# A change to a kernel

A Trainium2 kernel in Tile for eight cores. Each change is traced through the code before it is run; then its result is given, and at the end why.

## The inputs

From the reference program:

~~~python
D_MODEL = 1024
BATCH = 1
SEQ = 1024
DEPTH = 2
DEC_BATCH = 1
DEC_SEQ = 1024
PAST_LEN = 128
HEAD_DIM = 64
A_HEADS = 8
B_HEADS = 8
B_KV_HEADS = 2
A_WIDTH = A_HEADS * HEAD_DIM
B_WIDTH = B_HEADS * HEAD_DIM
B_KV_WIDTH = B_KV_HEADS * HEAD_DIM
MIX_WIDTH = A_WIDTH + B_WIDTH
ATTN_IN = 3 * A_WIDTH + B_WIDTH + 2 * B_KV_WIDTH + MIX_WIDTH
DILATED_PATTERNS = ((128, 1), (512, 4), (2048, 16))
ROPE_THETA = 500000.0
ROPE_DIM = HEAD_DIM // 4
AXIAL_THETA = 10000.0
GRID_W = 64
Q_BLOCK = 128
POOL_WINDOWS = (2, 4, 8, 16)
POOL_GROUPS = 4
POOL_WIDTH = D_MODEL
POOL_GROUP_DIM = POOL_WIDTH // POOL_GROUPS
NORM_EPS = 1e-6
NEG_INF = -1e30
kernel_name = 'hybrid_dilated_axial_pool_encoder'
_drawn_inputs = setup_float32
def setup_float32(seed: int = 0) -> dict:
    key = jax.random.key(0)
    ks = jax.random.split(key, 20)
    n_attn = (DEPTH + 1) // 2
    n_pool = DEPTH // 2
    f32 = jnp.float32
    nrm = lambda k, shp: jax.random.normal(k, shp, f32)
    return {
        'x_prompt': nrm(ks[0], (BATCH, SEQ, D_MODEL)),
        'x_sample': nrm(ks[1], (DEC_BATCH, DEC_SEQ, D_MODEL)),
        'c_prompt': nrm(ks[2], (BATCH, D_MODEL)),
        'c_sample': nrm(ks[3], (DEC_BATCH, D_MODEL)),
        'ada_w': nrm(ks[4], (DEPTH, D_MODEL, 3 * D_MODEL)) * (0.3 * D_MODEL ** -0.5),
        'ada_b': nrm(ks[5], (DEPTH, 3 * D_MODEL)) * 0.01,
        'pre_norm': 1.0 + 0.05 * nrm(ks[6], (DEPTH, D_MODEL)),
        'post_norm': 1.0 + 0.05 * nrm(ks[7], (DEPTH, D_MODEL)),
        'attn_w_in': nrm(ks[8], (n_attn, D_MODEL, ATTN_IN)) * D_MODEL ** -0.5,
        'attn_q_norm': 1.0 + 0.05 * nrm(ks[9], (n_attn, HEAD_DIM)),
        'attn_k_norm': 1.0 + 0.05 * nrm(ks[10], (n_attn, HEAD_DIM)),
        'attn_w_out': nrm(ks[11], (n_attn, MIX_WIDTH, D_MODEL)) * MIX_WIDTH ** -0.5,
        'pool_w_in': nrm(ks[12], (n_pool, D_MODEL, 2 * POOL_WIDTH)) * D_MODEL ** -0.5,
        'pool_w_grp': nrm(ks[13], (n_pool, POOL_GROUPS, POOL_GROUP_DIM, POOL_GROUP_DIM)) * POOL_GROUP_DIM ** -0.5,
        'pool_scale': 1.0 + 0.1 * nrm(ks[14], (n_pool, POOL_WIDTH)),
        'pool_w_out': nrm(ks[15], (n_pool, POOL_WIDTH, D_MODEL)) * POOL_WIDTH ** -0.5,
    }
def setup_float32(seed=0):
    import zlib
    import numpy as np
    out = dict(_drawn_inputs(seed))
    spreads = {}
    factors = {'ada_b': 3.244,
     'pre_norm': 3.012,
     'post_norm': 4.116,
     'attn_q_norm': 8.0,
     'attn_k_norm': 8.0,
     'pool_scale': 3.119}
    for name, (base, spread) in spreads.items():
        noise = np.random.default_rng([zlib.crc32(name.encode()), seed]).standard_normal(out[name].shape)
        drawn = base * np.exp(spread * noise) if base else spread * noise
        out[name] = __import__('jax').numpy.asarray(drawn.astype(out[name].dtype))
    for name, factor in factors.items():
        out[name] = (out[name] * factor).astype(out[name].dtype)
    return out
def setup_inputs():
    return {k: jnp.asarray(v).astype(jnp.bfloat16) for k, v in setup_float32(0).items()}
~~~

## The kernel

This version passes the check below.

~~~python
import contextlib
import numpy as np
import concourse.bass as bass
from concourse import mybir
from concourse.replica_groups import get_cc_xor_peer_info
F32 = mybir.dt.float32
BF = mybir.dt.bfloat16
H16 = mybir.dt.float16
ACT = mybir.ActivationFunctionType
ALU = mybir.AluOpType
AX = mybir.AxisListType
ET = mybir.EngineType
GROUPS = [list(range(8))]
MESH = ("core_a", "core_b", "hbm")
NT = 144
LNEXP = "natural_log_exp_and_others"
def input_shard_spec():
    return {"ada_w": (None, None, MESH), "ada_b": (None, MESH)}
def _bf(a):
    import ml_dtypes
    return np.ascontiguousarray(a.astype(ml_dtypes.bfloat16))
def _h(a):
    return np.ascontiguousarray(a.astype(np.float16))
def _tables():
    t = np.arange(1024, dtype=np.float64)
    T = {}
    inv = 500000.0 ** (-np.arange(0, 16, 2) / 16.0)
    ang = t[None, :] * inv[:, None]
    c = np.ones((64, 1024))
    s = np.zeros((64, 1024))
    c[0:8] = np.cos(ang)
    c[8:16] = np.cos(ang)
    s[0:8] = np.sin(ang)
    s[8:16] = -np.sin(ang)
    pa = np.zeros((128, 128))
    for h in (0, 64):
        for i in range(8):
            pa[h + i + 8, h + i] = 1
            pa[h + i, h + i + 8] = 1
    T["cA"] = _h(np.concatenate([c, c]))
    T["sA"] = _h(np.concatenate([s, s]))
    inv = 10000.0 ** (-np.arange(0, 32, 2) / 32.0)
    row = np.floor(t / 64)
    col = t % 64
    c = np.zeros((64, 1024))
    s = np.zeros((64, 1024))
    pb = np.zeros((64, 64))
    for o, pos in ((0, row), (32, col)):
        ang = pos[None, :] * inv[:, None]
        c[o:o + 16] = np.cos(ang)
        c[o + 16:o + 32] = np.cos(ang)
        s[o:o + 16] = -np.sin(ang)
        s[o + 16:o + 32] = np.sin(ang)
        for i in range(16):
            pb[o + i + 16, o + i] = 1
            pb[o + i, o + i + 16] = 1
    T["cB"] = _h(np.concatenate([c, c]))
    T["sB"] = _h(np.concatenate([s, s]))
    e64 = np.eye(64)
    z = np.zeros((64, 64))
    pbd = np.block([[pb, z], [z, pb]])
    dup_i = np.zeros((128, 128))
    dup_i[0:64] = np.concatenate([e64, e64], 1)
    dup_p = np.zeros((128, 128))
    dup_p[0:64] = np.concatenate([pb, pb], 1)
    on = np.kron(np.eye(2), np.ones((64, 64))) / 64.0
    ond = np.zeros((128, 128))
    ond[0:64] = 1 / 64.0
    ident = np.eye(128)
    onesH = np.zeros((128, 64))
    onesH[:, 0:16] = 1
    onesH[:, 48:64] = 1
    T["mh"] = _h(np.concatenate([ident, pa, pbd, dup_i, dup_p, on, ond, np.ones((128, 128)), onesH], 1))
    T["mb"] = _bf(np.concatenate([ident, ident * (-1.0 / 64)], 1))
    p = np.arange(128)[:, None]
    cc = np.arange(256)[None, :]
    nat = (cc - p >= 0) & (cc - p <= 128)
    NEG = -60000.0
    mult = []
    for b in range(2):
        d = 128 * b + p - cc
        mult.append((np.abs(d) <= 64).astype(int) + (d % 4 == 0))
    mult = np.stack(mult, 1)
    lg = np.where(mult == 0, NEG, np.where(mult == 2, np.log(2.0), 0.0))
    mx = np.where(mult == 0, NEG, 0.0)
    nm = np.where(nat, 0.0, NEG)
    T["mk"] = _h(np.concatenate([nm, lg.reshape(128, 512), mx.reshape(128, 512)], 1))
    T["mn"] = _bf(np.tile(np.where(nat, 3e38, 0.0), (1, 2)))
    pc = np.zeros((8, 128, 530))
    for r in range(8):
        tt = 128 * r + np.arange(128)
        for g, w in enumerate((1, 2, 4, 8)):
            cnt = np.clip(tt + w, 0, 1024) - np.clip(tt - w, 0, 1024)
            pc[r, :, 128 * g:128 * g + 128] = 1.0 / cnt
        m = np.ones(16)
        if r == 0:
            m[0:8] = 0
        if r == 7:
            m[8:16] = 0
        pc[r, :, 512:528] = m
        pc[r, :, 528] = 1.0 - r // 4
        pc[r, :, 529] = r // 4
    T["pc"] = _h(pc)
    return T
def kernel(tc, ins, outs):
    nc = tc.nc
    T = {k: nc.inline_tensor(v, name="tb_" + k) for k, v in _tables().items()}
    es = contextlib.ExitStack()
    with es:
        es.enter_context(nc.allow_non_contiguous_dma("small vectors"))
        es.enter_context(nc.allow_low_precision("fp16/bf16 operands"))
        es.enter_context(tc.manual_schedule(engines={ET.PE, ET.Activation, ET.DVE, ET.SP}))
        _body(tc, nc, T, ins, outs, es)
def _body(tc, nc, T, ins, outs, es):
    W = es.enter_context(tc.sbuf_pool(name="w", bufs=1))
    PS = es.enter_context(tc.psum_pool(name="ps", bufs=1))
    E = es.enter_context(tc.sbuf_pool(name="early", bufs=1))
    S1 = es.enter_context(tc.sbuf_pool(name="scr", bufs=2))
    mm, act, vec = nc.tensor.matmul, nc.scalar.activation, nc.vector
    def po(name):
        return [PS.tile([128, 512], F32, name=f"{name}_{hf}", tag="o", bufs=4) for hf in range(2)]
    def pst(name, shape=(128, 512), dt=F32):
        return PS.tile(list(shape), dt, name=name, tag="st", bufs=2)
    def pmx(name, shape=(128, 512), dt=F32):
        return PS.tile(list(shape), dt, name=name, tag="mx", bufs=2)
    QB, KV, QA, KA, VA, GA, GB = range(7)
    cT = W.tile([128, 2, 8], BF, name="cT")
    for q, k in enumerate(("c_prompt", "c_sample")):
        nc.sync.dma_start(out=cT[:, q, :], in_=ins[k][0].rearrange("(p k) -> p k", k=8))
    adaw = [E.tile([128, 8, 384], BF, name="adaw0", tag="big3"), W.tile([128, 8, 384], BF, name="adaw1", tag="aw")]
    nc.sync.dma_start(out=adaw[0][:], in_=ins["ada_w"][0].rearrange("(p k) n -> p k n", k=8))
    mh = W.tile([128, 8 * 128 + 64], H16, name="mh")
    mb = W.tile([128, 256], BF, name="mb")
    xb = E.tile([128, 8, 1024], BF, name="xb", tag="big0")
    win = W.tile([128, 8, 7, 128], BF, name="win")
    wsrc = ins["attn_w_in"][0].rearrange("(k p) n -> p k n", p=128)
    x0 = [W.tile([128, 1024], BF, name=f"x0_{s}") for s in range(2)]
    rope = W.tile([128, 4, 1024], H16, name="rope")
    adab = W.tile([128, 2, 3], BF, name="adab")
    vecs = W.tile([128, 5, 8], BF, name="vecs")
    gn = W.tile([128, 2], BF, name="gn")
    pc = W.tile([128, 530], H16, name="pc")
    VEC = (("pre_norm", 0), ("pre_norm", 1), ("post_norm", 0), ("post_norm", 1), ("pool_scale", 0))
    def lvec(eng, i):
        k, l = VEC[i]
        eng.dma_start(out=vecs[:, i, :], in_=ins[k][l].rearrange("(k p) -> p k", p=128))
    nc.scalar.dma_start(out=adab[:, 0, :], in_=ins["ada_b"][0].rearrange("(c p) -> p c", p=128))
    nc.scalar.dma_start(out=mh[:, 0:128], in_=T["mh"][:, 0:128])
    for arm in tc.SwitchCoreId([ET.SP], n=128):
        r = arm.logical % 8
        src = (ins["x_prompt"] if r < 4 else ins["x_sample"])[0].rearrange("(i p) n -> p i n", p=128)
        for q in range(4):
            nc.sync.dma_start(out=xb[:, 2 * q:2 * q + 2, :], in_=src[:, 2 * q:2 * q + 2, :])
        nc.sync.dma_start(out=pc[:, 512:530], in_=T["pc"][r, :, 512:530])
    lvec(nc.sync, 0)
    ident = mh[:, 0:128]
    permA, permB = mh[:, 128:256], mh[:, 256:384]
    onesB, ones = mh[:, 640:768], mh[:, 896:1024]
    identb, nident = mb[:, 0:128], mb[:, 128:256]
    small = W.tile([128, 64], F32, name="small")
    mhalf = small[:, 0:8]
    nc.gpsimd.memset(small[:, 0:8], -0.5)
    epst = small[:, 8:9]
    vec.memset(epst, 1e-6)
    A = es2 = None
    es2 = contextlib.ExitStack()
    A = es2.enter_context(tc.sbuf_pool(name="attn", bufs=1))
    S2 = es2.enter_context(tc.sbuf_pool(name="scr2", bufs=2))
    SP_ = es2.enter_context(tc.sbuf_pool(name="p", bufs=6))
    late = []
    def aug(nm, val, eng):
        t = A.tile([128, 1024], H16, name=nm)
        def f():
            eng.memset(t[64:128, :], 0.0)
            if val:
                eng.memset(t[64:65, :], val)
        if eng is vec:
            f()
        else:
            late.append(f)
        return t
    kBa = aug("kBa", 64.0, vec)
    qBa = [aug(f"qBa{h}", 0.0, vec) for h in range(2)]
    kAa = [aug(f"kAa{h}", 64.0, nc.gpsimd) for h in range(2)]
    qAa = [aug(f"qAa{h}", 0.0, nc.gpsimd) for h in range(2)]
    mzB = A.tile([128, 2, 8, 65], BF, name="mzB")
    nc.gpsimd.memset(mzB[:], 0.0)
    mzA = A.tile([128, 2, 16, 65], BF, name="mzA")
    mxp = A.tile([128, 2, 8, 2], F32, name="mxp")
    vnA = [A.tile([128, 8, 128], BF, name=f"vnA{h}") for h in range(2)]
    vcA = [A.tile([128, 8, 128], BF, name=f"vcA{h}") for h in range(2)]
    vB = [A.tile([128, 8, 128], BF, name=f"vB{h}") for h in range(2)]
    y = [A.tile([128, 8, 128], BF, name=f"y{g}") for g in range(2)]
    ya = [W.tile([128, 8, 128], BF, name=f"ya{g}") for g in range(2)]
    scs = W.tile([128, 2, 8], F32, name="scs")
    tnh = W.tile([128, 2, 8], F32, name="tnh")
    act(tnh[:], cT[:], ACT.Tanh, scale=0.5)
    nc.scalar.preload_act_table_set(LNEXP)
    vec.scalar_tensor_tensor(out=scs[:], in0=tnh[:], scalar=1.0, in1=cT[:], op0=ALU.add, op1=ALU.mult)
    scf = W.tile([128, 8, 2], H16, name="scf")
    vec.tensor_scalar(out=scf[:].rearrange("p k s -> p s k"), in0=scs[:], scalar1=0.5, scalar2=None, op0=ALU.mult)
    modl = [W.tile([128, 3, 2], F32, name=f"modl{l}") for l in range(2)]
    moda = [W.tile([128, 8, 3, 2], F32, name=f"moda{l}") for l in range(2)]
    def ada_mm(l, pm, ct):
        for k in range(8):
            mm(pm[:, ct, :], lhsT=adaw[l][:, k, 128 * ct:128 * ct + 128], rhs=scf[:, k, :], start=(k == 0), stop=(k == 7))
    def ada_send(l, pm):
        vec.tensor_tensor(out=modl[l][:], in0=pm[:], in1=adab[:, l, :].unsqueeze(2).to_broadcast([128, 3, 2]), op=ALU.add)
        if l == 0:
            vec.tensor_copy(win[:, 0:1, QB, 0:1].rearrange("p a b -> p (a b)"), modl[0][:, 0, 0:1])
        with tc.collective(replica_groups=GROUPS, shared_outs=[moda[l][:]], sems=1) as cc:
            inc = cc.remote_dma_broadcast_einops(moda[l][:], modl[l][:], remote_sem=cc.sems[0], repeat="R p c s -> S p R c s")
            cc.wait_inc(cc.sems[0], inc, acquire=[moda[l][:]])
    pm = pst("pm0", (128, 3, 2))
    for ct in range(3):
        ada_mm(0, pm, ct)
    ada_send(0, pm)
    for f in late:
        f()
    for arm in tc.SwitchCoreId([ET.SP], n=128):
        r = arm.logical % 8
        s, j = r // 4, r % 4
        def wl(ct, col, n=128, o=0):
            nc.sync.dma_start(out=win[:, :, ct, o:o + n], in_=wsrc[:, :, col:col + n])
        wl(QB, 1536 + 128 * j)
        wl(KV, 2048 + 64 * (j // 2), 64, 0)
        wl(KV, 2176 + 64 * (j // 2), 64, 64)
        nc.sync.dma_start(out=mh[:, 128:], in_=T["mh"][:, 128:])
        for o in (0, 64):
            nc.sync.dma_start(out=gn[o:o + 64, 0:1], in_=ins["attn_q_norm"][0].rearrange("(p o) -> p o", o=1))
        nc.sync.dma_start(out=gn[0:64, 1:2], in_=ins["attn_k_norm"][0].rearrange("(p o) -> p o", o=1))
        for i, k in enumerate(("cB", "sB")):
            nc.sync.dma_start(out=rope[:, i, :], in_=T[k][:])
        nc.sync.dma_start(out=mb[:], in_=T["mb"][:])
        wl(QA, 128 * j)
        wl(KA, 512 + 128 * j)
        for i, k in enumerate(("cA", "sA")):
            nc.sync.dma_start(out=rope[:, 2 + i, :], in_=T[k][:])
        wl(GB, 2304 + 512 + 128 * j)
        nc.sync.dma_start(out=adab[:, 1, :], in_=ins["ada_b"][1].rearrange("(c p) -> p c", p=128))
        nc.sync.dma_start(out=adaw[1][:], in_=ins["ada_w"][1].rearrange("(p k) n -> p k n", k=8))
        wl(VA, 1024 + 128 * j)
        wl(GA, 2304 + 128 * j)
        for q, xx in enumerate((ins["x_prompt"], ins["x_sample"])):
            nc.sync.dma_start(out=x0[q][:], in_=xx[0, 128 * r:128 * r + 128, :])
    for arm in tc.SwitchCoreId([ET.SP], n=128):
        nc.sync.dma_start(out=pc[:, 0:512], in_=T["pc"][arm.logical % 8, :, 0:512])
    mk = W.tile([128, 1280], H16, name="mk")
    nc.sync.dma_start(out=mk[:], in_=T["mk"][:])
    mn = W.tile([128, 512], BF, name="mn")
    nc.sync.dma_start(out=mn[:], in_=T["mn"][:])
    for i in range(1, 5):
        lvec(nc.sync, i)
    ssx = W.tile([128, 8], F32, name="ssx")
    rsx = W.tile([128, 8], F32, name="rsx")
    xn = E.tile([128, 8, 1024], H16, name="xn", tag="big1")
    hT = E.tile([128, 8, 1024], H16, name="hT", tag="big3")
    ph = [[PS.tile([128, 2, 512], H16, name=f"ph{hf}{kk}", tag=("o", ("st", "mx")[kk % 2])[hf], bufs=(4, 2)[hf]) for kk in range(4)] for hf in range(2)]
    def x_stats(q):
        i = 2 * q
        scr = S1.tile([128, 1024], BF, name="scr")
        act(scr[:], xb[:, i, :], ACT.Square, accum_out=ssx[:, i:i + 1])
        scr = S1.tile([128, 1024], BF, name="scr")
        vec.tensor_tensor_reduce(out=scr[:], in0=xb[:, i + 1, :], in1=xb[:, i + 1, :], op0=ALU.mult, op1=ALU.add, scale=1.0, scalar=0.0, accum_out=ssx[:, i + 1:i + 2])
        sl = slice(i, i + 2)
        act(rsx[:, sl], ssx[:, sl], ACT.Ln, scale=1.0 / 1024, bias=epst)
        act(rsx[:, sl], rsx[:, sl], ACT.Exp, scale=-0.5)
    def x_n(i):
        if i == 7:
            act(xn[:, i, :], xb[:, i, :], ACT.Copy, scale=rsx[:, i:i + 1])
        else:
            (nc.gpsimd if i in (1, 3) else vec).tensor_scalar(out=xn[:, i, :], in0=xb[:, i, :], scalar1=rsx[:, i:i + 1], scalar2=None, op0=ALU.mult)
    def x_tr(i):
        c = 128 * (i % 4)
        for k in range(8):
            nc.tensor.transpose(ph[i // 4][k // 2][:, k % 2, c:c + 128], xn[:, i, 128 * k:128 * k + 128], ident)
    a0 = W.tile([128, 8], F32, name="a0")
    m0v = moda[0][:].rearrange("p r c s -> p (r c) s")
    selF = W.tile([128, 2], F32, name="selF")
    gs = W.tile([128, 2], F32, name="gs")
    pk = W.tile([128, 4, 8], F32, name="pk")
    def pick_mod():
        vec.tensor_scalar(out=pk[:, 0:2, :], in0=m0v[:, 0:16, 0].rearrange("p (a k) -> p a k", a=2), scalar1=selF[:, 0:1], scalar2=None, op0=ALU.mult)
        vec.scalar_tensor_tensor(out=pk[:, 2:4, :], in0=m0v[:, 0:16, 1].rearrange("p (a k) -> p a k", a=2), scalar=selF[:, 1:2], in1=pk[:, 0:2, :], op0=ALU.mult, op1=ALU.add)
        vec.scalar_tensor_tensor(out=a0[:], in0=pk[:, 3, :], scalar=1.0, in1=vecs[:, 0, :], op0=ALU.add, op1=ALU.mult)
    sh0 = pk[:, 2, :]
    KORD = (0, 2, 1, 3, 4, 6, 5, 7)
    def h_half(hf, ks=KORD):
        sl = slice(512 * hf, 512 * hf + 512)
        for k in ks:
            src = ph[hf][k // 2][:, k % 2, :]
            if k % 4 < 2 or k == 7:
                vec.tensor_scalar(out=hT[:, k, sl], in0=src, scalar1=a0[:, k:k + 1], scalar2=sh0[:, k:k + 1], op0=ALU.mult, op1=ALU.add)
            else:
                act(hT[:, k, sl], src, ACT.Identity, scale=a0[:, k:k + 1], bias=sh0[:, k:k + 1])
    def proj_half(o, ct, hf):
        for k in KORD:
            mm(o[hf][:], lhsT=win[:, k, ct, :], rhs=hT[:, k, 512 * hf:512 * hf + 512], start=(k == KORD[0]), stop=(k == KORD[-1]))
    x_stats(0)
    x_stats(1)
    x_n(0)
    x_n(1)
    x_stats(2)
    x_n(2)
    x_n(3)
    x_stats(3)
    for i in (4, 5, 6, 7):
        x_n(i)
    for i in (0, 2, 1, 4, 5, 3, 6, 7):
        x_tr(i)
    vec.tensor_copy(selF[:], pc[:, 528:530])
    pick_mod()
    nc.gpsimd.memset(mzA[:], 0.0)
    for h in range(2):
        o1 = 64 * (1 - h)
        for t in (vB[h], vnA[h], vcA[h]):
            nc.gpsimd.memset(t[:, :, o1:o1 + 64], 1.0)
    hal = [W.tile([128, 2, 64], H16, name=f"hal{q}") for q in range(2)]
    for q in range(2):
        nc.gpsimd.memset(hal[q][:], 0.0)
    eb = [W.tile([128, 2, 64], H16, name=f"eb{q}") for q in range(2)]
    h_half(0)
    oqb, okv = po("pjQB"), po("pjKV")
    proj_half(oqb, QB, 0)
    h_half(1)
    vec.tensor_scalar(out=gs[:, 0:1], in0=gn[:, 0:1], scalar1=0.125, scalar2=None, op0=ALU.mult)
    vec.tensor_copy(gs[0:64, 1:2], gn[0:64, 1:2])
    proj_half(okv, KV, 0)
    pwsrc = ins["pool_w_in"][0].rearrange("(k p) n -> p k n", p=128)
    sqt = {nm: S1.tile([128, 1024], BF, name="sq" + nm, tag="scr") for nm in "qk"}
    rst = {nm: A.tile([128, 1024], H16, name="rs" + nm) for nm in "qk"}
    qg = A.tile([128, 1024], H16, name="qg", tag="base", bufs=2)
    kg = A.tile([128, 1024], H16, name="kg", tag="base", bufs=2)
    vTB = A.tile([128, 1024], BF, name="vTB")
    rt = {}
    def b_evac(nm, o, np_, hf):
        sl = slice(512 * hf, 512 * hf + 512)
        if nm == "q":
            vec.tensor_scalar(out=qg[:, sl], in0=o[hf][:], scalar1=gs[:, 0:1], scalar2=None, op0=ALU.mult)
        elif hf:
            vec.tensor_scalar(out=kg[0:64, sl], in0=o[hf][0:64, :], scalar1=gs[0:64, 1:2], scalar2=None, op0=ALU.mult)
        else:
            act(kg[0:64, sl], o[hf][0:64, :], ACT.Copy, scale=gs[0:64, 1:2])
        act(sqt[nm][0:np_, sl], o[hf][0:np_, :], ACT.Square)
        rt[nm, hf] = t2 = S2.tile([128, 512], H16, name="rt2", tag="rt2", bufs=3)
        nc.gpsimd.tensor_tensor(out=t2[0:np_, :], in0=(qg if nm == "q" else kg)[0:np_, sl], in1=rope[0:np_, 0, sl], op=ALU.mult)
    def b_mm(nm, np_, hf):
        sl = slice(512 * hf, 512 * hf + 512)
        pq = pmx(f"pq{nm}{hf}")
        mm(pq[0:np_, :], lhsT=onesB[0:np_, 0:np_], rhs=sqt[nm][0:np_, sl], start=True, stop=True)
        pp = pst(f"pp{nm}{hf}")
        base = qg if nm == "q" else kg
        mm(pp[0:np_, :], lhsT=permB[0:np_, 0:np_], rhs=base[0:np_, sl], start=True, stop=True)
        ln = S2.tile([128, 512], F32, name="ln", tag="f5", bufs=4)
        act(ln[0:np_, :], pq[0:np_, :], ACT.Ln, bias=epst[0:np_, :])
        act(rst[nm][0:np_, sl], ln[0:np_, :], ACT.Exp, scale=-0.5)
        t2 = rt[nm, hf]
        t1 = S2.tile([128, 512], H16, name="rt1")
        vec.tensor_tensor(out=t1[0:np_, :], in0=pp[0:np_, :], in1=rope[0:np_, 1, sl], op=ALU.mult)
        t3 = S2.tile([128, 512], H16, name="rt3")
        vec.tensor_tensor(out=t3[0:np_, :], in0=t1[0:np_, :], in1=t2[0:np_, :], op=ALU.add)
        for h, o in enumerate(qBa if nm == "q" else [kBa]):
            hs = slice(64 * h, 64 * h + 64)
            vec.tensor_tensor(out=o[0:64, sl], in0=t3[hs, :], in1=rst[nm][hs, sl], op=ALU.mult)
    b_evac("q", oqb, 128, 0)
    b_evac("k", okv, 64, 0)
    proj_half(oqb, QB, 1)
    b_mm("q", 128, 0)
    b_evac("q", oqb, 128, 1)
    proj_half(okv, KV, 1)
    b_evac("k", okv, 64, 1)
    b_mm("k", 64, 0)
    def smaxB(h, i, kh):
        ss = pmx(f"sb{h}{i}{kh}")
        mm(ss[:], lhsT=qBa[h][:, 128 * i:128 * i + 128], rhs=kBa[:, 512 * kh:512 * kh + 512], start=True, stop=True)
        vec.tensor_reduce(out=mxp[:, h, i, kh:kh + 1], in_=ss[:], axis=AX.X, op=ALU.max)
    def rowB(h):
        vec.tensor_tensor(out=mzB[:, h, :, 64], in0=mxp[:, h, :, 0], in1=mxp[:, h, :, 1], op=ALU.max)
        for hf in range(2):
            pr = pmx(f"prB{h}{hf}")
            for c in range(4):
                mm(pr[0:65, 128 * c:128 * c + 128], lhsT=mzB[:, h, 4 * hf + c, :], rhs=nident, start=True, stop=True)
            (nc.scalar.copy, vec.tensor_copy)[hf](qBa[h][64:65, 512 * hf:512 * hf + 512], pr[64:65, :])
    class Bg:
        def __init__(self):
            self.q, self.late = [], []
        def add(self, f):
            self.q.append(f)
        def at(self, d, f):
            self.late.append([d, f])
        def step(self, n=1):
            for _ in range(n):
                for e in list(self.late):
                    e[0] -= 1
                    if e[0] < 0:
                        self.late.remove(e)
                        e[1]()
                if self.q:
                    self.q.pop(0)()
        def drain(self):
            while self.q or self.late:
                self.step()
    bg = Bg()
    def add_proj(ct, nm, evac):
        cell = {}
        def piece(hf, k):
            def f():
                if "o" not in cell:
                    cell["o"] = po("pj" + nm)
                o = cell["o"]
                mm(o[hf][:], lhsT=win[:, k, ct, :], rhs=hT[:, k, 512 * hf:512 * hf + 512], start=(k == 0), stop=(k == 7))
                if k == 7:
                    evac(o, hf)
            return f
        for hf in range(2):
            for k in range(8):
                bg.add(piece(hf, k))
    def evacA(nm, augs, scale):
        base = A.tile([128, 1024], H16, name=nm + "0", tag="base", bufs=2)
        def f(o, hf):
            sl = slice(512 * hf, 512 * hf + 512)
            if scale == 1.0:
                nc.scalar.copy(base[:, sl], o[hf][:])
            else:
                nc.scalar.mul(base[:, sl], o[hf][:], scale)
            t1 = S2.tile([128, 512], H16, name="rt1")
            bg.at(2, lambda: vec.tensor_tensor(out=t1[:], in0=base[:, sl], in1=rope[:, 3, sl], op=ALU.mult))
            t2 = S2.tile([128, 512], H16, name="rt2", tag="rt2", bufs=3)
            nc.gpsimd.tensor_tensor(out=t2[:], in0=base[:, sl], in1=rope[:, 2, sl], op=ALU.mult)
            cell = {}
            def r1():
                cell["pp"] = pp = pst(f"pp{nm}{hf}")
                mm(pp[:], lhsT=permA, rhs=t1[:], start=True, stop=False)
                mm(pp[:], lhsT=ident, rhs=t2[:], start=False, stop=True)
            def r2():
                for h in range(2):
                    nc.scalar.copy(augs[h][0:64, sl], cell["pp"][64 * h:64 * h + 64, :])
            bg.at(8, r1)
            bg.at(9, r2)
        return f
    sg = [None, None]
    def evac_gate(g, nm):
        sg[g] = A.tile([128, 1024], BF, name="sg" + nm)
        th = S1.tile([128, 1024], BF, name="th", tag="scr")
        def f(o, hf):
            sl = slice(512 * hf, 512 * hf + 512)
            act(th[:, sl], o[hf][:], ACT.Tanh, scale=0.5)
            bg.at(4, lambda: vec.scalar_tensor_tensor(out=sg[g][:, sl], in0=th[:, sl], scalar=1.0, in1=o[hf][:], op0=ALU.add, op1=ALU.mult))
        return f
    nrm = {}
    def normalise(o, h, g):
        vs, ds = slice(64 * h, 64 * h + 64), slice(64 * (1 - h), 64 * (1 - h) + 64)
        sls = [slice(512 * hf, 512 * hf + 512) for hf in range(2)]
        def tl(nm, hf):
            if (nm, g, hf) not in nrm:
                nrm[nm, g, hf] = S2.tile([128, 512], F32 if nm == "l" else BF, name="n" + nm, tag="f5" if nm == "l" else "r" + nm, bufs=4 if nm == "l" else 2)
            return nrm[nm, g, hf]
        def ln(hf):
            act(tl("l", hf)[vs, :], o[hf][ds, :], ACT.Ln)
        def ex(hf):
            act(tl("d", hf)[:], tl("l", hf)[:], ACT.Exp, scale=-1.0)
        def og(hf):
            vec.scalar_tensor_tensor(out=tl("g", hf)[vs, :], in0=o[hf][vs, :], scalar=0.5, in1=sg[g][vs, sls[hf]], op0=ALU.mult, op1=ALU.mult)
        def fin_(hf):
            vec.tensor_tensor(out=y[g][:, 4 * hf:4 * hf + 4, :].rearrange("p s t -> p (s t)"), in0=tl("g", hf)[:], in1=tl("d", hf)[:], op=ALU.mult)
        own = [lambda: (ln(0), og(1)), lambda: (ln(1), og(0))]
        return own if h == 0 else own + [lambda: (ex(0), fin_(0)), lambda: (ex(1), fin_(1))]
    def exchange(g):
        with tc.collective(replica_groups=GROUPS, shared_outs=[ya[g][:]], sems=1) as cc:
            inc = cc.remote_dma_broadcast_einops(ya[g][:], y[g][:], remote_sem=cc.sems[0], rearrange="R p S t -> S p R t")
            cc.wait_inc(cc.sems[0], inc, acquire=[ya[g][:]])
    def attnB(h, o):
        pend = None
        for k in range(8):
            for hf in range(2):
                st = pst(f"stB{h}{k}{hf}")
                mm(st[:], lhsT=kBa[:, 128 * k:128 * k + 128], rhs=qBa[h][:, 512 * hf:512 * hf + 512], start=True, stop=True)
                p = SP_.tile([128, 512], BF, name="pB")
                act(p[:], st[:], ACT.Exp)
                yield
                if pend:
                    pend()
                def pend(p=p, k=k, hf=hf):
                    mm(o[hf][:], lhsT=vB[h][:, k, :], rhs=p[:], start=(k == 0), stop=(k == 7))
        yield
        pend()
    maskN = mk[:, 0:256]
    maskL = mk[:, 256:768].rearrange("p (b c) -> p b c", b=2)
    maskX = mk[:, 768:1280].rearrange("p (b c) -> p b c", b=2)
    qc = [qAa[h][:].rearrange("p (t r) -> p r t", r=4) for h in range(2)]
    kc = [kAa[h][:].rearrange("p (t r) -> p r t", r=4) for h in range(2)]
    def nat_range(i):
        lo = max(128 * i - 64, 0)
        hi = min(128 * i + 192, 1024)
        return lo, hi, lo - (128 * i - 64)
    def smaxA(h, u):
        ss = pmx(f"sa{u}{h}", (128, 2, 256))
        todo = []
        for q in range(2):
            idx = 2 * u + q
            if idx < 8:
                lo, hi, o = nat_range(idx)
                n = hi - lo
                l, rr, msk = qAa[h][:, 128 * idx:128 * idx + 128], kAa[h][:, lo:hi], maskN[:, o:o + n]
            else:
                r, b = (idx - 8) // 2, (idx - 8) % 2
                n = 256
                l, rr, msk = qc[h][:, r, 128 * b:128 * b + 128], kc[h][:, r, :], maskX[:, b, :]
            mm(ss[:, q, 0:n], lhsT=l, rhs=rr, start=True, stop=True)
            todo.append((q, n, msk, idx))
        for q, n, msk, idx in todo:
            sc = S2.tile([128, 256], BF, name="sascr")
            vec.tensor_tensor_reduce(out=sc[:, 0:n], in0=ss[:, q, 0:n], in1=msk, op0=ALU.add, op1=ALU.max,
                                     scale=1.0, scalar=-1e30, accum_out=mzA[:, h, idx, 64:65])
    def rowA(h, hf):
        sl = slice(512 * hf, 512 * hf + 512)
        pn = pmx(f"prN{h}{hf}")
        for c in range(4):
            mm(pn[0:65, 128 * c:128 * c + 128], lhsT=mzA[:, h, 4 * hf + c, :], rhs=nident, start=True, stop=True)
        tn = S2.tile([65, 512], F32, name="tn", tag="f5", bufs=4)
        nc.scalar.copy(tn[64:65, :], pn[64:65, :])
        pq = pmx(f"prC{h}{hf}", (128, 128, 4))
        for r in range(4):
            mm(pq[0:65, :, r], lhsT=mzA[:, h, 8 + 2 * r + hf, :], rhs=nident, start=True, stop=True)
        vec.tensor_tensor(out=qAa[h][64:65, sl], in0=tn[64:65, :], in1=pq[64:65].rearrange("p a b -> p (a b)"), op=ALU.min)
    firstA = {}
    def sA(h, u):
        st = (pst, pmx)[u % 2](f"stA{h}{u}", (128, 2, 256))
        for q in range(2):
            if u < 4:
                i = 2 * u + q
                lo, hi, c0 = nat_range(i)
                n = hi - lo
                mm(st[:, q, c0:c0 + n], lhsT=kAa[h][:, 128 * i:128 * i + 128], rhs=qAa[h][:, lo:hi], start=True, stop=True)
            else:
                r, b = u - 4, q
                mm(st[:, q, :], lhsT=ident, rhs=maskL[:, b, :], start=True, stop=False, skip_group_check=True)
                mm(st[:, q, :], lhsT=kc[h][:, r, 128 * b:128 * b + 128], rhs=qc[h][:, r, :], start=False, stop=True, skip_group_check=True)
        p = SP_.tile([128, 2, 256], BF, name="pB")
        lo_ = 64 if u == 0 else 0
        hi_ = 448 if u == 3 else 512
        pf, sf = p[:].rearrange("p a b -> p (a b)"), st[:].rearrange("p a b -> p (a b)")
        act(pf[:, lo_:hi_], sf[:, lo_:hi_], ACT.Exp)
        if u < 4:
            vec.tensor_tensor(out=pf[:, lo_:hi_], in0=pf[:, lo_:hi_], in1=mn[:, lo_:hi_], op=ALU.min)
        def pv(ob, lhsT, rhs, bank):
            mm(ob, lhsT=lhsT, rhs=rhs, start=(h, bank) not in firstA, stop=True, skip_group_check=True)
            firstA[h, bank] = 1
        def pvs():
            o = oA[h]
            oc = [o[hf][:].rearrange("p (t r) -> p r t", r=4) for hf in range(2)]
            for q in range(2):
                if u < 4:
                    i = 2 * u + q
                    lo, hi, c0 = nat_range(i)
                    for bank in range(2):
                        a, b = max(lo, 512 * bank), min(hi, 512 * bank + 512)
                        if a < b:
                            pv(o[bank][:, a - 512 * bank:b - 512 * bank], vnA[h][:, i, :], p[:, q, c0 + a - lo:c0 + b - lo], bank)
                else:
                    r = u - 4
                    for bank in range(2):
                        pv(oc[bank][:, r, :], vcA[h][:, 2 * r + q, :], p[:, q, 128 * bank:128 * bank + 128], bank)
        return pvs
    add_proj(QA, "QA", evacA("qa", qAa, 0.125))
    add_proj(KA, "KA", evacA("ka", kAa, 1.0))
    add_proj(GB, "GB", evac_gate(1, "b"))
    bg.step(6)
    b_mm("q", 128, 1)
    bg.step(2)
    b_mm("k", 64, 1)
    for hf in range(2):
        nc.scalar.copy(vTB[64:128, 512 * hf:512 * hf + 512], okv[hf][64:128, :])
    bg.step(4)
    pwout = E.tile([128, 8, 1024], BF, name="pwout", tag="big0")
    nc.sync.dma_start(out=pwout[:], in_=ins["pool_w_out"][0].rearrange("(k p) n -> p k n", p=128))
    pwinu = E.tile([128, 8, 1024], BF, name="pwinu", tag="big1")
    nc.sync.dma_start(out=pwinu[:], in_=pwsrc[:, :, 0:1024])
    pwing = E.tile([128, 8, 1024], BF, name="pwing", tag="big2")
    nc.sync.dma_start(out=pwing[:], in_=pwsrc[:, :, 1024:2048])
    order = [(i, 0) for i in range(4)] + [(i, 1) for i in range(4)] + [(i, kh) for i in range(4, 8) for kh in range(2)]
    for i, kh in order:
        smaxB(0, i, kh)
        bg.step(2)
    pvb = pst("pvb", (128, 8, 64), BF)
    for i in range(8):
        nc.tensor.transpose(pvb[:, i, :], vTB[64:128, 128 * i:128 * i + 128], identb[64:128, 64:128])
    rowB(0)
    for h in range(2):
        nc.scalar.copy(vB[h][:, :, 64 * h:64 * h + 64], pvb[:])
    pm1 = pst("pm1", (128, 3, 2))
    for ct in range(3):
        ada_mm(1, pm1, ct)
    ada_send(1, pm1)
    wgrp = W.tile([128, 4, 2, 256], BF, name="wgrp", tag="aw")
    nc.sync.dma_start(out=wgrp[:], in_=ins["pool_w_grp"][0].rearrange("g (k p) n -> p g k n", p=128))
    bg.drain()
    G = W.tile([128, 2, 2, 8], H16, name="G")
    a1 = W.tile([128, 2, 8], F32, name="a1")
    s1 = W.tile([128, 2, 8], F32, name="s1")
    psc = W.tile([128, 8], F32, name="psc")
    Gb = W.tile([128, 4, 1024], H16, name="Gb")
    DR = es.enter_context(tc.tile_pool(name="dram", bufs=1, space=bass.MemoryType.DRAM))
    def mod_vectors():
        mv = [moda[l][:].rearrange("p r c s -> p (r c) s") for l in range(2)]
        for s in range(2):
            for l in range(2):
                vec.tensor_tensor(out=G[:, l, s, :], in0=mv[l][:, 16:24, s], in1=vecs[:, 2 + l, :], op=ALU.mult)
            vec.tensor_copy(s1[:, s, :], mv[1][:, 0:8, s])
            vec.scalar_tensor_tensor(out=a1[:, s, :], in0=mv[1][:, 8:16, s], scalar=1.0, in1=vecs[:, 1, :], op0=ALU.add, op1=ALU.mult)
        vec.tensor_scalar(out=psc[:], in0=vecs[:, 4, :], scalar1=0.5, scalar2=None, op0=ALU.mult)
    def mod_rows():
        pg = pmx("pg", (32, 128), H16)
        nc.tensor.transpose(pg[:], G[:].rearrange("p l s k -> p (l s k)"), ident)
        gt = W.tile([32, 128], H16, name="gt")
        vec.tensor_copy(gt[:], pg[:])
        gd = DR.tile([32, 128], H16, name="gd")
        nc.sync.dma_start(out=gd[:], in_=gt[:])
        nc.sync.dma_start(out=Gb[:].rearrange("p q n -> p (q n)"), in_=gd[:].rearrange("q p -> (q p)").partition_broadcast(128))
    vTA = A.tile([128, 1024], BF, name="vTA")
    add_proj(GA, "GA", evac_gate(0, "a"))
    def vA_tiles(nm, dst, src):
        pv = pmx("pv" + nm, (128, 8, 128), BF)
        for i in range(8):
            nc.tensor.transpose(pv[:, i, :], src(i), identb)
        for h in range(2):
            vec.tensor_copy(dst[h][:, :, 64 * h:64 * h + 64], pv[:, :, 64 * h:64 * h + 64])
    vTAc = vTA[:].rearrange("p (t r) -> p r t", r=4)
    oB = [None, None]
    oB[0] = po("oB0")
    gB = [attnB(0, oB[0]), None]
    for n, _ in enumerate(gB[0]):
        if n == 16:
            oB[1] = po("oB1")
            gB[1] = attnB(1, oB[1])
            next(gB[1])
        for i in range(16 * n // 14, 16 * (n + 1) // 14):
            if i < 16:
                smaxB(1, i // 2, i % 2)
        if n == 14:
            rowB(1)
        if n == 6:
            mod_vectors()
        if n == 8:
            mod_rows()
        bg.step(2 if n < 4 else 1)
        if n < 16 and n % 2:
            smaxA(0, n // 2)
        if n == 14:
            nc.scalar.preload_act_table_set(LNEXP)
    bg.drain()
    n0 = normalise(oB[0], 0, 1)
    add_proj(VA, "VA", lambda o, hf: nc.scalar.copy(vTA[:, 512 * hf:512 * hf + 512], o[hf][:]))
    for n, _ in enumerate(gB[1]):
        if n < 8:
            smaxA(1, n)
        if 1 <= n < 3:
            n0[n - 1]()
        if n >= 3:
            bg.step(2)
        if 8 <= n < 12:
            rowA((n - 8) // 2, n % 2)
        if n == 12:
            vA_tiles("n", vnA, lambda i: vTA[:, 128 * i:128 * i + 128])
        if n == 14:
            vA_tiles("c", vcA, lambda i: vTAc[:, i // 2, 128 * (i % 2):128 * (i % 2) + 128])
    bg.drain()
    wout = E.tile([128, 8, 1024], BF, name="wout", tag="big3")
    nc.sync.dma_start(out=wout[:], in_=ins["attn_w_out"][0].rearrange("(k p) n -> p k n", p=128))
    oA = [po("oA0"), None]
    n1 = normalise(oB[1], 1, 1)
    nA = normalise(oA[0], 0, 0)
    pend = []
    for i in range(16 + 3):
        if i < 16:
            pend.append(sA(i // 8, i % 8))
        if i < 4:
            n1[i]()
        if i == 4:
            exchange(1)
        if i == 10:
            oA[1] = po("oA1")
        if i in (12, 14):
            nA[(i - 12) // 2]()
        if i >= 3:
            pend[i - 3]()
    for f in normalise(oA[1], 1, 0):
        f()
    exchange(0)
    es2.close()
    S2 = es.enter_context(tc.sbuf_pool(name="scr3", bufs=2))
    R = es.enter_context(tc.sbuf_pool(name="rows", bufs=1))
    m0 = [po("m0_0"), [pmx(f"m0_1{hf}") for hf in range(2)]]
    def m0_half(g, s):
        for hf in range(2):
            for jj in range(4):
                mm(m0[s][hf][:], lhsT=ya[g][:, 4 * s + jj, :], rhs=wout[:, 4 * g + jj, 512 * hf:512 * hf + 512],
                   start=(g == 1 and jj == 0), stop=(g == 0 and jj == 3))
    for g in (1, 0):
        for s in range(2):
            m0_half(g, s)
    HALF = (slice(0, 512), slice(512, 1024))
    finr = {(s, hf, far): R.tile([128, 3 + far, 512], BF, name=f"fin{s}{hf}{far}") for s in range(2) for hf in range(2) for far in range(2)}
    cc = es.enter_context(tc.collective(replica_groups=GROUPS, shared_outs=[h[:] for h in hal] + [t[:] for t in finr.values()], sems=11))
    sm = W.tile([128, 4, 8], F32, name="sm")
    hT1 = [R.tile([128, 8, NT], H16, name=f"hT1_{s}") for s in range(2)]
    x1 = [R.tile([128, 1024], BF, name=f"x1_{s}") for s in range(2)]
    fo = [R.tile([128, 1024], BF, name=f"fo_{s}") for s in range(2)]
    mg = [R.tile([128, 512], F32, name=f"mg{s}") for s in range(2)]
    tt = [R.tile([128, 512], H16, name=f"tt{s}") for s in range(2)]
    dgt = [R.tile([128, 128], BF, name=f"dgt{s}") for s in range(2)]
    class Resid:
        def __init__(self, m, row, q, res, out):
            self.m, self.a, self.q, self.res, self.out, self.s = m, sm[:, row, :], q, res, out, row % 2
        def sq(self, hf):
            scr = S1.tile([128, 1024], BF, name="scr")
            act(scr[:, 0:512], self.m[hf][:], ACT.Square, scale=1.0 / 32, accum_out=self.a[:, hf:hf + 1])
            if hf == 0:
                self.eps()
        def sq2(self, hf):
            scr = S1.tile([128, 1024], BF, name="scr")
            act(scr[:, 0:512], self.out[:, HALF[hf]], ACT.Square, scale=1.0 / 32, accum_out=self.a[:, 4 + hf:5 + hf])
            if hf == 0:
                self.eps(4)
        def rs(self, o=0):
            d = self.a[:, o + 2:o + 3]
            act(d, self.a[:, o + 1:o + 2], ACT.Ln, bias=self.a[:, o + 3:o + 4])
            act(d, d, ACT.Exp, scale=-0.5)
        def eps(self, o=0):
            nc.gpsimd.tensor_scalar(out=self.a[:, o + 3:o + 4], in0=self.a[:, o:o + 1], scalar1=1e-6, scalar2=None, op0=ALU.add)
        def mg(self):
            vec.tensor_tensor(out=mg[self.s][:], in0=self.m[0][:], in1=Gb[:, self.q, 0:512], op=ALU.mult)
        def tt(self):
            act(tt[self.s][:], self.m[1][:], ACT.Copy, scale=self.a[:, 2:3])
        def x0(self):
            vec.scalar_tensor_tensor(out=self.out[:, HALF[0]], in0=mg[self.s][:], scalar=self.a[:, 2:3], in1=self.res[:, HALF[0]], op0=ALU.mult, op1=ALU.add)
        def x1(self):
            b = HALF[1]
            vec.tensor_tensor(out=self.out[:, b], in0=tt[self.s][:], in1=Gb[:, self.q, b], op=ALU.mult)
            vec.tensor_tensor(out=self.out[:, b], in0=self.out[:, b], in1=self.res[:, b], op=ALU.add)
        def dg(self):
            vec.tensor_scalar(out=dgt[self.s][:], in0=identb, scalar1=self.a[:, 6:7], scalar2=None, op0=ALU.mult)
    pt1 = {}
    def s_tr(t):
        pt1[t] = [(pst, pmx)[t](f"pt1{t}{e}", (128, 4, 128)) for e in range(2)]
        for k in range(8):
            mm(pt1[t][k % 2][:, k // 2, :], lhsT=x1[t][:, 128 * k:128 * k + 128], rhs=dgt[t][:], start=True, stop=True)
    def s_ev(t):
        for k in range(8):
            if k % 2:
                vec.tensor_scalar(out=hT1[t][:, k, 8:136], in0=pt1[t][1][:, k // 2, :], scalar1=a1[:, t, k:k + 1], scalar2=s1[:, t, k:k + 1], op0=ALU.mult, op1=ALU.add)
            else:
                act(hT1[t][:, k, 8:136], pt1[t][0][:, k // 2, :], ACT.Identity, scale=a1[:, t, k:k + 1], bias=s1[:, t, k:k + 1])
    def v8(ap):
        return ap.rearrange("p (k t) -> p k t", k=8)
    def s_edge(t):
        vec.tensor_copy(v8(eb[t][:, 0, :]), hT1[t][:, :, 8:16])
        vec.tensor_copy(v8(eb[t][:, 1, :]), hT1[t][:, :, 128:136])
    def halo(t):
        for arm in tc.SwitchCoreId([ET.Pool], n=128):
            r = arm.logical % 8
            n = 0
            for e, q in ((0, r - 1), (1, r + 1)):
                if 0 <= q < 8:
                    peer = get_cc_xor_peer_info(arm.logical, r ^ q)
                    cc.remote_dma(hal[t][:, 1 - e, :], eb[t][:, e, :], remote_sem=cc.sems[t], pid=peer.peer_pid,
                                  routing_id=peer.peer_routing_id, dma_engine_mask=peer.peer_dma_mask)
                    n += get_cc_xor_peer_info(arm.logical - r + q, r ^ q).peer_dma_mask.bit_count()
            cc.wait_inc(cc.sems[t], n, acquire=[hal[t][:]])
    def halo_copy(t):
        vec.tensor_copy(hT1[t][:, :, 0:8], v8(hal[t][:, 0, :]))
        vec.tensor_copy(hT1[t][:, :, 136:144], v8(hal[t][:, 1, :]))
    invc = pc[:, 0:512].rearrange("p (g t) -> p g t", g=4)
    sgp, u_, pl_, om_, y1_, m1_ = {}, {}, {}, {}, {}, {}
    og_ = {}
    def gate(s, cs):
        if s not in og_:
            og_[s] = po(f"og{s}")
        for c in cs:
            for k in range(8):
                mm(og_[s][c // 4][:, 128 * (c % 4):128 * (c % 4) + 128], lhsT=pwing[:, k, 128 * c:128 * c + 128], rhs=hT1[s][:, k, 8:136], start=(k == 0), stop=(k == 7))
    def gate_act(s):
        og = og_[s]
        th = S2.tile([128, 1024], BF, name="th")
        sgp[s] = R.tile([128, 8, 128], BF, name=f"sgp{s}")
        for hf in range(2):
            sl = slice(512 * hf, 512 * hf + 512)
            act(th[:, sl], og[hf][:], ACT.Tanh, scale=0.5)
            vec.scalar_tensor_tensor(out=sgp[s][:, 4 * hf:4 * hf + 4, :].rearrange("p a b -> p (a b)"), in0=th[:, sl], scalar=1.0, in1=og[hf][:], op0=ALU.add, op1=ALU.mult)
        nc.gpsimd.tensor_tensor(out=sgp[s][:], in0=sgp[s][:], in1=psc[:].unsqueeze(2).to_broadcast([128, 8, 128]), op=ALU.mult)
    for q in range(2):
        u_[q] = R.tile([128, 8, NT], H16, name=f"u{q}")
        pl_[q] = R.tile([128, 8, 128], H16, name=f"pl{q}")
        y1_[q] = R.tile([128, 8, 128], BF, name=f"y1{q}")
    def u_mm(s, g):
        pu = (pst, pmx)[g % 2](f"pu{s}{g}", (128, 2, NT))
        for c in range(2):
            for k in range(8):
                mm(pu[:, c, :], lhsT=pwinu[:, k, 256 * g + 128 * c:256 * g + 128 * c + 128], rhs=hT1[s][:, k, :], start=(k == 0), stop=(k == 7))
        nc.scalar.copy(u_[s][:, 2 * g:2 * g + 2, :], pu[:])
    def pool(s, g):
        c = slice(2 * g, 2 * g + 2)
        u = w = u_[s][:, c, :]
        for i, (lo, hi, d) in enumerate(((1, 144, 1), (2, 143, 2), (4, 141, 4), (8, 136, 8))[:g + 1]):
            n = S2.tile([128, 2, NT], H16, name=f"win{i}")
            h = d // 2
            a, b = (lo - 1, lo) if i == 0 else (lo - h, lo + h)
            vec.tensor_tensor(out=n[:, :, lo:hi], in0=w[:, :, a:a + hi - lo], in1=w[:, :, b:b + hi - lo], op=ALU.add)
            w = n
        pl = pl_[s][:, c, :]
        vec.tensor_tensor(out=pl, in0=w[:, :, 8:136], in1=invc[:, g:g + 1, :].to_broadcast([128, 2, 128]), op=ALU.mult)
        vec.tensor_tensor(out=pl, in0=pl, in1=u[:, :, 8:136], op=ALU.subtract)
    om_g = {}
    def grp(s, gs_):
        if s not in om_g:
            om_g[s] = po(f"om{s}")
        for g in gs_:
            for d in range(2):
                for c in range(2):
                    o = 256 * (g % 2) + 128 * d
                    mm(om_g[s][g // 2][:, o:o + 128], lhsT=wgrp[:, g, c, 128 * d:128 * d + 128], rhs=pl_[s][:, 2 * g + c, :], start=(c == 0), stop=(c == 1))
    def y1f(s, hf):
        sl = slice(4 * hf, 4 * hf + 4)
        vec.tensor_tensor(out=y1_[s][:, sl, :].rearrange("p a b -> p (a b)"), in0=om_g[s][hf][:],
                          in1=sgp[s][:, sl, :].rearrange("p a b -> p (a b)"), op=ALU.mult)
    def m1(s, qs, hfs=(0, 1)):
        if s not in m1_:
            m1_[s] = [pst("m1_1a"), pmx("m1_1b")] if s else po("m1_0")
        m = m1_[s]
        for q in qs:
            for hf in hfs:
                for kt in range(4 * q, 4 * q + 4):
                    mm(m[hf][:], lhsT=y1_[s][:, kt, :], rhs=pwout[:, kt, HALF[hf]], start=(kt == 4), stop=(kt == 3))
    def send(s, hf):
        for arm in tc.SwitchCoreId([ET.Pool], n=128):
            r = arm.logical % 8
            if r:
                far = int(r >= 4)
                peer = get_cc_xor_peer_info(arm.logical, r)
                cc.remote_dma(finr[s, hf, far][:, r - 4 * far - (1 - far), :], fo[s][:, HALF[hf]], remote_sem=cc.sems[2 + 4 * s + 2 * hf + far],
                              local_sem=cc.sems[10], pid=peer.peer_pid, routing_id=peer.peer_routing_id, dma_engine_mask=peer.peer_dma_mask)
            else:
                for far, ranks in enumerate((range(1, 4), range(4, 8))):
                    n = sum(get_cc_xor_peer_info(arm.logical + q, q).peer_dma_mask.bit_count() for q in ranks)
                    cc.wait_inc(cc.sems[2 + 4 * s + 2 * hf + far], n, acquire=[finr[s, hf, far][:]])
    def store(s):
        dst = outs[s][0].rearrange("(r p) n -> p r n", p=128)
        for arm in tc.SwitchCoreId([ET.SP], n=128):
            r = arm.logical % 8
            nc.sync.dma_start(out=dst[:, r, :], in_=fo[s][:])
            if r == 0:
                for hf in range(2):
                    for far in range(2):
                        nc.sync.dma_start(out=dst[:, 1 + 3 * far:4 + 4 * far, HALF[hf]], in_=finr[s, hf, far][:])
    def sent():
        for arm in tc.SwitchCoreId([ET.Pool], n=128):
            r = arm.logical % 8
            if r:
                n = 4 * get_cc_xor_peer_info(arm.logical, r).peer_dma_mask.bit_count()
                cc.wait_inc(cc.sems[10], n, acquire_for_writing=[fo[0][:], fo[1][:]], block_collective=True)
    def final(s):
        z = Resid(m1_[s], 2 + s, 2 + s, x1[s], fo[s])
        z.sq(0)
        z.mg()
        yield
        z.sq(1)
        z.rs()
        z.tt()
        z.x0()
        send(s, 0)
        yield
        z.x1()
        send(s, 1)
        store(s)
    P, S = (Resid(m0[t], t, t, (x0[0], x0[1])[t], x1[t]) for t in range(2))
    P.sq(0)
    P.mg()
    P.sq(1)
    P.rs()
    P.tt()
    P.x0()
    P.x1()
    S.sq(0)
    P.sq2(0)
    P.sq2(1)
    S.mg()
    P.rs(4)
    P.dg()
    s_tr(0)
    S.sq(1)
    s_ev(0)
    s_edge(0)
    halo(0)
    S.rs()
    S.tt()
    S.x0()
    S.x1()
    S.sq2(0)
    S.sq2(1)
    gate(0, range(5))
    S.rs(4)
    nc.scalar.preload_act_table_set("exp_and_others")
    S.dg()
    halo_copy(0)
    s_tr(1)
    s_ev(1)
    s_edge(1)
    halo(1)
    gate(0, range(5, 8))
    gate_act(0)
    for g in (3, 2):
        u_mm(0, g)
        pool(0, g)
    halo_copy(1)
    for g in (1, 0):
        u_mm(0, g)
        pool(0, g)
    gate(1, range(8))
    gate_act(1)
    nc.scalar.preload_act_table_set(LNEXP)
    grp(0, (3, 2, 1, 0))
    y1f(0, 1)
    y1f(0, 0)
    for g in (3, 2):
        u_mm(1, g)
        pool(1, g)
    m1(0, (1, 0))
    f0 = final(0)
    grp(1, (3, 2))
    next(f0)
    y1f(1, 1)
    next(f0)
    next(f0, None)
    u_mm(1, 1)
    pool(1, 1)
    u_mm(1, 0)
    pool(1, 0)
    m1(1, (1,), (0,))
    grp(1, (1, 0))
    y1f(1, 0)
    m1(1, (1,), (1,))
    m1(1, (0,))
    for _ in final(1):
        pass
    sent()
~~~

## The check

Each version is built for the chip and then run in the instruction-level simulator with its race detector on. The run must end, and the outputs must be finite and agree with the reference within bounds. A version can fail by a data race, a semaphore race, a deadlock, NaN or inf, wrong values, a read of memory that it has not written, or a refusal by the build. The simulator fills memory that was never written with NaN and refuses most reads of bytes that still belong to an earlier tile. Tile gives a tile its slot at its first write; tiles of one tag take their slots in the order in which the code first writes them, while other ready work may be reordered; a deadlock over slots is found when the kernel is built.

## Change 1, to the kernel above

~~~diff
--- before.py
+++ after.py
@@ -166,7 +166,7 @@
     es2 = contextlib.ExitStack()
     A = es2.enter_context(tc.sbuf_pool(name="attn", bufs=1))
     S2 = es2.enter_context(tc.sbuf_pool(name="scr2", bufs=2))
-    SP_ = es2.enter_context(tc.sbuf_pool(name="p", bufs=6))
+    SP_ = es2.enter_context(tc.sbuf_pool(name="p", bufs=8))
     late = []
     def aug(nm, val, eng):
         t = A.tile([128, 1024], H16, name=nm)
@@ -644,46 +644,51 @@
         if n == 8:
             mod_rows()
         bg.step(2 if n < 4 else 1)
-        if n < 16 and n % 2:
+        if n < 10 and n % 2:
             smaxA(0, n // 2)
-        if n == 14:
+        if n == 12:
             nc.scalar.preload_act_table_set(LNEXP)
     bg.drain()
     n0 = normalise(oB[0], 0, 1)
     add_proj(VA, "VA", lambda o, hf: nc.scalar.copy(vTA[:, 512 * hf:512 * hf + 512], o[hf][:]))
+    oA, pend = [None, None], []
+    def stepA():
+        i = len(pend)
+        if i == 0:
+            oA[0] = po("oA0")
+        pend.append(sA(i // 8, i % 8) if i < 16 else None)
+        if i >= 3:
+            pend[i - 3]()
     for n, _ in enumerate(gB[1]):
-        if n < 8:
-            smaxA(1, n)
+        if n < 11:
+            smaxA(*((0, 5 + n) if n < 3 else (1, n - 3)))
         if 1 <= n < 3:
             n0[n - 1]()
         if n >= 3:
             bg.step(2)
-        if 8 <= n < 12:
-            rowA((n - 8) // 2, n % 2)
-        if n == 12:
+        if n in (4, 5, 12, 13):
+            rowA(n // 12, n % 4 if n < 12 else n - 12)
+        if n == 11:
             vA_tiles("n", vnA, lambda i: vTA[:, 128 * i:128 * i + 128])
-        if n == 14:
+        if n == 13:
             vA_tiles("c", vcA, lambda i: vTAc[:, i // 2, 128 * (i % 2):128 * (i % 2) + 128])
+        if n >= 12:
+            stepA()
     bg.drain()
     wout = E.tile([128, 8, 1024], BF, name="wout", tag="big3")
     nc.sync.dma_start(out=wout[:], in_=ins["attn_w_out"][0].rearrange("(k p) n -> p k n", p=128))
-    oA = [po("oA0"), None]
     n1 = normalise(oB[1], 1, 1)
     nA = normalise(oA[0], 0, 0)
-    pend = []
-    for i in range(16 + 3):
-        if i < 16:
-            pend.append(sA(i // 8, i % 8))
-        if i < 4:
-            n1[i]()
-        if i == 4:
+    for i in range(len(pend), 16 + 3):
+        if i < 9:
+            n1[i - 5]()
+        if i == 9:
             exchange(1)
         if i == 10:
             oA[1] = po("oA1")
         if i in (12, 14):
             nA[(i - 12) // 2]()
-        if i >= 3:
-            pend[i - 3]()
+        stepA()
     for f in normalise(oA[1], 1, 0):
         f()
     exchange(0)
~~~

### Trace

1. The hunks, in order.
   - `SP_` goes from `bufs=6` to `bufs=8` (tag `pB`, 1024 bytes per slot per partition).
   - In the `gB[0]` loop, `smaxA(0, ...)` runs only for odd n < 10, and the table preload moves to n == 12.
   - `oA, pend` and `stepA` now come before the `gB[1]` loop. They use tag `o`, and through `sA` the tags `st`, `mx` and `pB`.
   - In the `gB[1]` loop, `smaxA`, `rowA` and `vA_tiles` get new trip numbers, and `stepA()` runs for n >= 12.
   - The tail loop runs `range(len(pend), 19)`, with `n1[i - 5]` under `i < 9` and `exchange(1)` at i == 9.

2. Space. The growth is 2 x 1024 = 2048 bytes per partition. While `attn` is open:
   - `early` is 4 x 16384 = 65536, and `scr` is 4096.
   - `attn` is 14336 + 2080 + 4160 + 128 + 12288 + 4096 + 4096 + 4096 + 2048 + 4096 + 2048 = 53472.
   - `scr2` is 3072 + 8192 + 2048 + 2048 + 2048 + 2048 + 1024 = 20480, and `p` is 8192.
   - `w` is about 55800, with `win` 14336, `rope` 8192, `Gb` 8192 and `adaw1` 6144 the largest.
   - The sum is about 207600 against about 208 KiB, so it fits.

3. Trip counts of the generators. `attnB` yields once per (k, hf), 16 times, and once more before the last `pend()`, 17 in all. `enumerate(gB[0])` therefore gives n = 0..16. At n == 16 `next(gB[1])` takes the first yield of the second generator. `enumerate(gB[1])` is left with 16 yields, n = 0..15.

4. Coverage of `smaxA`. The first loop has n = 1, 3, 5, 7, 9, giving `smaxA(0, 0..4)`. The second has n = 0, 1, 2, giving `(0, 5)`, `(0, 6)`, `(0, 7)`, and n = 3..10, giving `(1, 0..7)`. All sixteen calls occur once. `rowA(0, 0)` and `rowA(0, 1)` run at n = 4 and 5 (`n // 12` is 0, `n % 4` is 0 and 1), after `mzA[:, 0]` is complete at n = 2. `rowA(1, 0)` and `rowA(1, 1)` run at n = 12 and 13, after n = 10. Row 64 of `qAa[h]` is overwritten only after that head's `smaxA` reads.

5. Is `vTA` written before `vA_tiles("n", ...)` at n == 11? `add_proj(VA, ...)` queues 16 pieces, and `bg.step(2)` begins at n = 3. The pieces finish at n = 10, with evacuations at n = 6 and n = 10. Both halves precede n = 11, and `vA_tiles("c", ...)` follows at n = 13.

6. Tag `o` with four slots. At the loop's start `oB0` and `oB1` fill it. `pjVA` is first written at n = 3, after `n0[0]` and `n0[1]` have read `oB0` at n = 1, 2. `oA0` is requested at n = 12 but first written by `pend[0]()`, at i = 3, which is n = 15. `pjVA` was read out by n = 10, so its slots are free by then. No slot cycle appears.

7. `stepA` in the loop. It runs at n = 12, 13, 14, 15, so i = 0, 1, 2, 3. `sA(0, 0)` to `sA(0, 3)` need row 64 of `qAa[0]`, complete at n = 5. `pend[0]` at i = 3 reads `vnA[0]`, filled at n = 11. `vcA` is first read by unit u = 4, at i = 7. In `pB`, the order is B, A0, B, A1, B, A2, A3; at most four A tiles and one or two B tiles are live, which eight slots hold.

8. The length of `pend` on leaving the loop is therefore 4, while `n1[i - 5]` is written as though the tail began at i = 5. The tail is `range(4, 19)`. At i = 4 the test `i < 9` holds and the call is `n1[-1]()`. Python accepts the index: `n1` has four entries, so `n1[-1]` is `n1[3]`, which is `lambda: (ex(1), fin_(1))`.

9. What does that first call read? `ex(1)` is `act(tl("d", hf)[:], tl("l", hf)[:], ACT.Exp, scale=-1.0)`, all 128 partitions of the tile `("l", 1, 1)`. Its writers are the `ln(1)` calls, `act(tl("l", hf)[vs, :], ...)`. For h = 0, `n0[1]` ran at n = 2 with `vs` = 0:64. For h = 1, `vs` = 64:128 is written only by `n1[1]`, which runs at i = 6. At i = 4 partitions 64..127 have no writer under this tile.

10. Could an earlier write cover those bytes? The `f5` slots were used before by `ln` tiles from `b_mm`, some covering only partitions 0..63. The bytes either belong to an earlier tile or were never written. Both kinds of read are refused or give NaN. No dependency can delay the read behind `n1[1]`, because the code puts that write later and Activation is under `manual_schedule`; the Trainium skill's PSUM page states that the ScalarE queue is strict FIFO.

11. `fin_(1)` has the same fault. It reads `tl("g", 1)[:]` whole; `og(1)` for h = 0 filled 0:64 at n = 1, while the h = 1 half comes from `n1[0]` at i = 5.

12. Would the values heal? At i = 5..8 `n1[0]` to `n1[3]` run in the proper order, and `ex(1)` and `fin_(1)` at i = 8 rewrite the `d` tile and half 1 of `y[1]`. `exchange(1)` at i = 9 then sends correct data. So the outputs could come out right, but the read at i = 4 has already taken place.

13. The rest of the tail. `oA[1]` is requested at i == 10 and first written at i = 11 by `pend[8]`; `oB1` was last read by `n1` at i = 6. `nA` at i = 12, 14 follows `pend[7]` at i = 10. Nothing else breaks.

14. Weighing. One fault stands, present on every schedule: at i = 4 `n1[-1]()` makes the Activation engine read partitions 64..127 of an `nl` tile before their first write. NaN on the way is the same fault seen later, and wrong final values are unlikely. The forecast is a refused read of unwritten or stale memory.

Verdict before the run: it reads memory that it has not written, or goes out of bounds (chance of passing: 4 in 100).

### Result

The version read memory that it had not written, or went out of bounds.

~~~text
concourse.bass_interp.WorkerFailure: Worker process crashed during simulation: 1 (exit code 1), 2 (exit code 1), 3 (exit code 1), 4 (exit code 1), 5 (exit code 1), 6 (exit code 1), 7 (exit code 1), 8 (exit code 1)
Worker 1 raised RuntimeError: Attempt to read data for sbuf tensor nl_4423 (id: 156) accessed memory that's partially uninitialized
(The other workers' errors are in this exception's `raised`, and on stderr.)
~~~

## Trying a fix

Steps 8 to 10 already found this: `nl_4423` is the `nl` tile of `tl("l", 1)`, and "partially uninitialized" is its half 64..127 at i = 4. The repair must keep `n1[i - 5]` from a negative index; bounding the test leaves the traced trips 5 to 8 unchanged.

~~~diff
--- before.py
+++ after.py
@@ -681,5 +681,5 @@
     nA = normalise(oA[0], 0, 0)
     for i in range(len(pend), 16 + 3):
-        if i < 9:
+        if 5 <= i < 9:
             n1[i - 5]()
         if i == 9:
~~~

With the lower bound, `n1[0]` to `n1[3]` run once each at i = 5 to 8, so both `ln` and `og` halves precede `ex` and `fin_`, and `exchange(1)` at i = 9 follows. No tile or byte is added. `oA1` is first written at i = 11, after `oB1` is read at i = 5 and 6. The remaining risk is a fault in the rest of the interleaving, hidden so far by the crash; the counts of `smaxA`, `rowA` and `stepA` show none. Chance of passing: 91 in 100.

The patched version passed the check.

The run confirms that the lower bound in `if 5 <= i < 9:` removes the refused read and that the rest of the interleaving passes the check; the patched version was not run on a chip. The patch cures the order. It keeps every move of the change; at i = 4 the tail now calls no `n1` step. By the code, starting `stepA()` at n = 11 would also begin the tail at 5; not run.

## Why change 1 failed

The deciding rule is the check's own: a version fails by a read of memory that it has not written, even where a later write would put the values right. In the original kernel `for i in range(16 + 3)` with `n1[i]` under `i < 4` called `n1[0]` to `n1[3]` in order, and no index was negative.

By the code a chip would likely not be harmed: `n1[3]` runs again at i = 8 and rewrites the whole `d` tile and that half of `y[1]` before `exchange(1)` at i = 9. Not run.

The trace in hindsight. Step 8 decided it, and step 9 followed it to the unwritten partitions. Step 6 is inexact in one place: at the start of the `gB[1]` loop `oB1` has only been requested. Its two tiles are first written, and so get their slots, just before n = 1 and n = 2, which leaves the step's conclusion as it is. Step 12's claim that the values would heal agrees with the code, but the failing version was not run to the end. The second early read, step 11's `fin_(1)` on `ng`, has the same cause, and the patched version does not have it, since `n1[0]` and `n1[1]` now come before `n1[3]`. Step 2's sum rests on "about 55800" for `w`, an estimate.

To carry over. When a change moves loop trips into an earlier loop and re-bases an index such as `n1[i - 5]`, count the trips already taken: a start one too low gives index -1, which Python accepts and which runs the last step first.
